# A change to a kernel

A Trainium2 kernel in raw Bass. Each change is traced through the code before it is run; then its result is given, and at the end why.

## The inputs

From the reference program:

~~~python
D_MODEL = 1024
BATCH = 1
SEQ = 512
DEPTH = 2
HEAD_DIM = 64
N_HEADS_A = D_MODEL // (2 * HEAD_DIM)
N_KV_GROUPS = 2
HEADS_PER_GROUP = N_HEADS_A // N_KV_GROUPS
A_WIDTH = N_HEADS_A * HEAD_DIM
KV_WIDTH = N_KV_GROUPS * HEAD_DIM
ROPE_DIM = HEAD_DIM // 4
ROPE_THETA = 500000.0
CMP_BLOCK = 32
CMP_STRIDE = 16
CMP_HIDDEN = 2 * HEAD_DIM
SEL_BLOCK = 64
SEL_TOPK = 16
WINDOW = 512
Q_CHUNK = 128
N_BRANCH = 3
CONV_WIDTH = 3
B_WIDTH = D_MODEL - A_WIDTH
P_IN = A_WIDTH + 6 * KV_WIDTH + N_BRANCH * N_HEADS_A + 3 * B_WIDTH
POOL_WINDOWS = (2, 4, 8, 16)
POOL_GROUP = D_MODEL // len(POOL_WINDOWS)
D_FF = 2816
N_EVEN = (DEPTH + 1) // 2
N_ODD = DEPTH // 2
EPS = 1e-6
NEG = -1e30
kernel_name = 'hybrid_nsa_shortconv_pool_macaron'
_drawn_inputs = setup_inputs
def setup_inputs(seed: int = 0) -> dict:
    key = jax.random.key(seed)
    ks = jax.random.split(key, 20)
    f32 = jnp.float32
    def nrm(k, shape, fan_in):
        return jax.random.normal(k, shape, f32) * (fan_in ** -0.5)
    def gain(k, shape):
        return 1.0 + 0.02 * jax.random.normal(k, shape, f32)
    x = jax.random.normal(ks[0], (BATCH, SEQ, D_MODEL), f32)
    positions = jnp.broadcast_to(jnp.arange(SEQ, dtype=jnp.int32), (BATCH, SEQ))
    return {
        'x': x,
        'positions': positions,
        'ffn_norm': gain(ks[1], (DEPTH, 2, D_MODEL)),
        'ffn_w_gate': nrm(ks[2], (DEPTH, 2, D_MODEL, D_FF), D_MODEL),
        'ffn_w_up': nrm(ks[3], (DEPTH, 2, D_MODEL, D_FF), D_MODEL),
        'ffn_w_down': nrm(ks[4], (DEPTH, 2, D_FF, D_MODEL), D_FF),
        'mix_norm': gain(ks[5], (DEPTH, D_MODEL)),
        'hyb_w_in': nrm(ks[6], (N_EVEN, D_MODEL, P_IN), D_MODEL),
        'hyb_q_norm': gain(ks[7], (N_EVEN, HEAD_DIM)),
        'hyb_k_norm': gain(ks[8], (N_EVEN, N_BRANCH, HEAD_DIM)),
        'hyb_cmp_pos': 0.02 * jax.random.normal(ks[9], (N_EVEN, 2, CMP_BLOCK, HEAD_DIM), f32),
        'hyb_cmp_w1': nrm(ks[10], (N_EVEN, 2, CMP_BLOCK * HEAD_DIM, CMP_HIDDEN), CMP_BLOCK * HEAD_DIM),
        'hyb_cmp_w2': nrm(ks[11], (N_EVEN, 2, CMP_HIDDEN, HEAD_DIM), CMP_HIDDEN),
        'hyb_conv_w': nrm(ks[12], (N_EVEN, CONV_WIDTH, B_WIDTH), CONV_WIDTH),
        'hyb_w_out': nrm(ks[13], (N_EVEN, A_WIDTH + B_WIDTH, D_MODEL), A_WIDTH + B_WIDTH),
        'pool_w': nrm(ks[14], (N_ODD, len(POOL_WINDOWS), POOL_GROUP, POOL_GROUP), POOL_GROUP),
        'pool_scale': 0.5 + 0.05 * jax.random.normal(ks[15], (N_ODD, D_MODEL), f32),
    }
def setup_inputs(seed=0):
    import zlib
    import numpy as np
    out = dict(_drawn_inputs(seed))
    spreads = {}
    factors = {'ffn_norm': 3.444,
     'hyb_q_norm': 8.0,
     'hyb_k_norm': 8.0,
     'hyb_cmp_pos': 8.0,
     'pool_scale': 8.0}
    for name, (base, spread) in spreads.items():
        noise = np.random.default_rng([zlib.crc32(name.encode()), seed]).standard_normal(out[name].shape)
        drawn = base * np.exp(spread * noise) if base else spread * noise
        out[name] = jnp.asarray(drawn.astype(out[name].dtype))
    for name, factor in factors.items():
        out[name] = (out[name] * factor).astype(out[name].dtype)
    return out
~~~

## The kernel

This version passes the check below. Parts that the changes do not touch are left out, as marked.

~~~python
from contextlib import ExitStack
import numpy as np
import concourse.bass as bass
from concourse import mybir
F32 = mybir.dt.float32
F32R = mybir.dt.float32r
BF16 = mybir.dt.bfloat16
I32 = mybir.dt.int32
ALU = mybir.AluOpType
ACT = mybir.ActivationFunctionType
AX_X = mybir.AxisListType.X
P = 128
# ... lines 13 to 16 left out
KF = F // P
KH2 = KF // 2
DH = 64
# ... lines 20 to 22 left out
NCP = 32
# ... lines 24 to 31 left out
FIRST, LAST = 2, KF // 2 - 1
STEPS = LAST - FIRST + 1
FORMS = 7
HALVES = STEPS - 1
TAIL_TILES = KF - 2 * HALVES
H = T // 2
WP = KD * P
UNITS = 8 + FORMS * STEPS + 2 * HALVES + KD
U_FFN = {0: 0}
U_MIX = U_FFN[0] + UNITS
U_LOOP = U_MIX + 6
U_OUT = U_LOOP + 16
U_FFN[1] = U_OUT + KD
U_FFN[2] = U_FFN[1] + UNITS
U_TAIL = U_FFN[2] + UNITS - 2
U_GROUP = (U_TAIL + 1, U_TAIL + 3, U_TAIL + 4, U_TAIL + 5)
U_FFN[3] = U_TAIL + 6
U_END = U_FFN[3] + UNITS
BLOCKS = [KD] * U_END
DMAS = [1] * U_END
STARTS = (0, U_MIX, U_FFN[2], U_FFN[3])
SLOT = [(n - max(at for at in STARTS if at <= n)) % 4 for n in range(U_END)]
W_AT = [n % 3 * WP for n in range(U_END)]
def u_form(ffn, s, m):
    return U_FFN[ffn] + 8 + (FORMS + 2) * (s - FIRST) + m
def u_half(ffn, h, i):
    return u_form(ffn, FIRST + h, FORMS + i)
def u_last(ffn, d):
    return u_form(ffn, LAST, FORMS + d) + (ffn == 2 and d == KD - 1)
FORM_OF = {u_form(ffn, s, m): (ffn, s, m) for ffn in range(4) for s in range(FIRST, LAST + 1) for m in range(FORMS)}
HALF_OF = {u_half(ffn, h, i): (ffn, h, i) for ffn in range(4) for h in range(HALVES) for i in range(2)}
LAST_OF = {u_last(ffn, d): (ffn, d) for ffn in range(4) for d in range(KD)}
MADE_AS = {3: 1, 4: 2, 2: 3, 5: 4}
def step_landed_by(ffn, s):
    each = 128 * len(range(FIRST + (s - FIRST) % 2, LAST + 1, 2)) + 32
    return ffn * each + 128 * ((s - FIRST) // 2 + 1)
def summed_by(ffn, s, count):
    return 16 * (4 * ((STEPS - 1) * ffn + s - FIRST - 1) + count)
def half_landed_by(ffn, h):
    return 32 * (HALVES * ffn + h + 1)
def last_landed_by(ffn, d):
    return step_landed_by(ffn, LAST - 1 if d < 4 else LAST) + 32
for ffn in range(4):
    for j in range(UNITS + (4 if ffn == 2 else 0)):
        n = U_FFN[ffn] + j
        if j >= 8:
            DMAS[n] = 0
    for d in range(KD):
        BLOCKS[u_last(ffn, d)] = TAIL_TILES
for n in U_GROUP:
    BLOCKS[n] = 4
for u in range(4):
    DMAS[U_LOOP + 4 * u] = 2
for u in range(KD):
    DMAS[U_OUT + u] = 3
def landed_by(n):
    return 16 * sum(DMAS[m] for m in range(n + 1) if SLOT[m] == SLOT[n])
XG_OF = {version: version for version in range(6)}
WINDOWS = (2, 4, 8, 16)
BAND_AT = (0, 129, 260, 395)
N_BAND = 538
SUMS_OF = {1: 1, 2: 2, 3: 3, 5: 4}
COPY_ORDER = (0, 1, 4, 3, 2, 5, 6, 7)
FIRST_ORDER = (1, 0, 2, 3, 4, 5, 6, 7)
STATS = ["x0", "x1", "ks", "kw", "q0", "q1", "q2", "kc", "q3", "x2", "x3", "x4", "x5"]
AUX = ["gains", "rows", "t_vs", "t_vw", "t_gates", "t_hid", "w2", "rot_kc", "t_vc"]
LAST_P = 23
ROTATED = {"ks": (0, 1), "kw": (1, 1), "q0": (0, 2), "q3": (0, 5)}
OUT_PARTS = ((0, 2), (2, 4), (4, 6), (6, 7))
# ... lines 101 to 108 left out
def shape_constants():
    c = np.zeros((P, N_CONST + 2 * N_BAND), np.float32)
    r = np.arange(P)
    c[:, C_ID:C_ID + P] = np.eye(P)
# ... lines 113 to 121 left out
    c[:, C_MASK:C_MASK + P] = np.where(r[None, :] > r[:, None], NEG, 0.0)
    n = np.arange(NCP)
    for q in range(NQ):
        bad = (16 * n[None, :] + 31 > q * P + r[:, None]) | (n[None, :] >= NC)
        c[:, C_CMASK + q * NCP:C_CMASK + (q + 1) * NCP] = np.where(bad, NEG, 0.0)
    c[:, C_VALID] = r >= 31
    c[:, C_SEL:C_SEL + 24] = r[:, None] % 32 == np.arange(24)[None, :]
    for g, w in enumerate(WINDOWS):
        later = np.arange(P - 1 + w)[None, :] - r[:, None]
        inside = (later >= 0) & (later < w)
        counts = np.minimum(np.arange(P - 1 + w) + 1, w)[None, :]
        for at, many in ((0, w), (N_BAND, counts)):
            c[:, N_CONST + at + BAND_AT[g]:N_CONST + at + BAND_AT[g] + P - 1 + w] = inside / many - (later == 0)
    return c
def circle_parts():
    out, rest = [], 2 * np.pi
    for bits in (9, 20):
        part = np.floor(rest * 2.0 ** bits) / 2.0 ** bits
        out.append(float(part))
        rest -= part
    return out + [float(np.float32(rest))]
PI_PARTS = circle_parts()
ROUND = 1.5 * 2.0 ** 23
# ... lines 145 to 148 left out
def build(nc, A, out):
    with ExitStack() as ctx:
        def sb(name, shape, dt=F32, where=ctx):
            return where.enter_context(nc.sbuf_tensor(name, shape, dt))
        def sem(name):
            return ctx.enter_context(nc.semaphore(name))
# ... lines 155 to 179 left out
        ang, turns, step_ = sin_t[:, 0:T], cos_t[:, 0:T], raw[:, 3, KH2 * P - T:KH2 * P]
# ... lines 181 to 278 left out
        angle_ready = sem("angle_ready")
# ... lines 280 to 312 left out
        c_max_step = sem("c_max_step")
        c_shifted = sem("c_shifted")
        c_total_step = sem("c_total_step")
        c_exp_done = sem("c_exp_done")
        c_sum_step = sem("c_sum_step")
        c_scale_ready = sem("c_scale_ready")
        c_p_scaled = sem("c_p_scaled")
        c_pt_done = sem("c_pt_done")
        c_pt_ready = sem("c_pt_ready")
        pt_by_act = sem("pt_by_act")
        pt_by_dve = sem("pt_by_dve")
        pv_done = sem("pv_done")
        o_hi_ready = sem("o_hi_ready")
        o_lo_ready = sem("o_lo_ready")
        band_landed = sem("band_landed")
        z_done = sem("z_done")
        z_by_act = sem("z_by_act")
        z_by_dve = sem("z_by_dve")
        band_done = sem("band_done")
        out_turned = sem("out_turned")
        out_copied = sem("out_copied")
        out_stored = sem("out_stored")
        step_landed = [sem(f"step_landed{b}") for b in range(2)]
        half_landed = sem("half_landed")
        mix_landed = sem("mix_landed")
        x_scaled = sem("x_scaled")
        t_step = sem("t_step")
        t_made = sem("t_made")
        xt_hi_ready = sem("xt_hi_ready")
        xt_lo_ready = sem("xt_lo_ready")
        s_made = sem("s_made")
        s_summed = sem("s_summed")
        negated = sem("negated")
        snapped = sem("snapped")
        added = sem("added")
        pair_scaled = sem("pair_scaled")
        last_scaled = sem("last_scaled")
        pair_silu = sem("pair_silu")
        pair_product = sem("pair_product")
        turn_hi_ready = sem("turn_hi_ready")
        turn_lo_ready = sem("turn_lo_ready")
        part_added = sem("part_added")
        ident = consts[:, C_ID:C_ID + P]
        ones = consts[:, C_ONE:C_ONE + P]
        block_ones = consts[:, C_BLK:C_BLK + P]
        rot = consts[:, C_ROT:C_ROT + P]
        freq = consts[:, C_FREQ:C_FREQ + 1]
        select = consts[:, C_SEL:C_SEL + 24]
        raw_flat = raw[:, :, :].rearrange("p s w -> p (s w)")
        s1 = raw_flat[:, 4 * WP:5 * WP]
        raw_c = scratch[:, :, :].rearrange("p s w -> p (s w)")
        def weight(w, n, first, end):
            return w[:, W_AT[n] + first:W_AT[n] + end]
        def step_at(s):
            return raw_flat[:, 0:4 * WP] if (s - FIRST) % 2 else raw_b[:, :]
        def last_at(half):
            return step_at(LAST - 1 + half)[:, 0:TAIL_TILES * 4 * P]
        def quarter_row(s, a, kh):
            return step_at(s)[:, (2 * a + kh) * WP:(2 * a + kh + 1) * WP]
        def quarter(s, a, kh):
            return as_form(quarter_row(s, a, kh))
        def as_form(w):
            return w.rearrange("p (m k f) -> p m k f", m=2, f=P)
# ... lines 376 to 395 left out
        def q_of(ffn, s):
            return STEPS * ffn + s - FIRST
# ... lines 398 to 443 left out
        def _(sp):
# ... lines 445 to 448 left out
            def load(n, i, *parts):
                at_least(sp, lo_ready, n - 3 + 4 * i)
                for dst, src in parts:
                    sp.dma_start(dst, src).then_inc(raw_landed[SLOT[n]], 16)
# ... lines 453 to 494 left out
            def load_last(ffn, half):
                sp.wait_ge(lo_ready, u_form(ffn, LAST - 1 + half, 6) + 1)
                w = A["ffn_w_down"][ffn // 2, ffn % 2][:, half * 4 * P:(half + 1) * 4 * P]
                each = TAIL_TILES // 2
                for part_ in range(2):
                    f = 2 * HALVES + part_ * each
                    sp.dma_start(last_at(half)[:, part_ * each * 4 * P:(part_ + 1) * each * 4 * P].rearrange("p (k c) -> p k c", k=each),
                                 blocks_of(w[f * P:(f + each) * P, :])).then_inc(step_landed[(LAST - 1 + half - FIRST) % 2], 16)
            def load_forms(ffn):
# ... lines 504 to 507 left out
                for s in range(FIRST + 2, LAST + 1):
# ... lines 509 to 584 left out
        def _(pe):
# ... lines 586 to 590 left out
            def stat(index, weights, source, cols_=T):
                at_least(pe, ms_ready, index)
                mm(ps_stat[:, 0:cols_], weights, source, start=True, stop=True).then_inc(stat_done, 1)
# ... lines 594 to 765 left out
            def last_round(ffn, version_out):
# ... lines 767 to 774 left out
                pe.wait_ge(turn_lo_ready, q_of(ffn, LAST))
# ... lines 776 to 779 left out
                pe.wait_ge(turn_lo_ready, q_of(ffn, LAST) + 1)
# ... lines 781 to 797 left out
            def run_ffn(ffn, version, version_out):
                up(ffn, version, 0, True)
                up(ffn, version, 1, False)
                for s in range(FIRST, LAST + 1):
                    for m in range(FORMS):
                        form(ffn, s, m)
                    if s < LAST:
# ... lines 805 to 833 left out
            def turn_values(name, count, source):
                aux_start(name)
                pe.wait_ge(proj_scaled, count)
                for q in range(NQ):
                    t = nc.tensor.transpose(ps_aux[:, q * P:(q + 1) * P], source[:, q * P:(q + 1) * P], ident)
# ... lines 839 to 1057 left out
                    pe.wait_ge(x_ready, KD * 4 + KD)
                for k in range(2):
                    mix(2, b, k)
            pe.wait_ge(lo_ready, U_GROUP[3] + 1)
            pe.wait_ge(xg_lo_ready, KD * XG_OF[4] + 7)
            for b in range(NQ - 1):
                mix(3, b, 0)
            token_sums()
            pe.wait_ge(ms_ready, STATS.index("x4") + 1)
            mix(2, NQ - 1, 0)
            mix(2, NQ - 1, 1).then_inc(unit_done, 1)
            mix(3, NQ - 1, 0)
            pe.wait_ge(xg_lo_ready, KD * XG_OF[4] + 8)
            for b in range(NQ):
                mix(3, b, 1).then_inc(z_done if b < NQ - 1 else unit_done, 1)
            pe.wait_ge(band_landed, 16 * 3)
            for d in range(KD):
                band_product(d)
            run_ffn(3, 5, 6)
        @block.scalar
        def _(act):
            def copy(dst, src):
                return nc.scalar.copy(dst, src)
            def split(n, i=0):
                n += 4 * i
                at_least(act, unit_done, n - 2)
                if n in FORM_OF:
                    ffn, s, m = FORM_OF[n]
                    if m in MADE_AS and s == FIRST:
                        act.wait_ge(s_made, 4 * ffn + MADE_AS[m])
                    elif m in MADE_AS:
                        act.wait_ge(s_summed, summed_by(ffn, s, MADE_AS[m]))
                    else:
                        act.wait_ge(step_landed[(s - FIRST) % 2], step_landed_by(ffn, s))
                elif n in HALF_OF:
                    act.wait_ge(half_landed, half_landed_by(*HALF_OF[n][:2]))
                elif n in LAST_OF:
                    ffn, d = LAST_OF[n]
                    act.wait_ge(step_landed[(LAST - 1 + d // 4 - FIRST) % 2], last_landed_by(ffn, d))
                elif n in U_GROUP:
                    act.wait_ge(mix_landed, 16 * 4)
                else:
                    act.wait_ge(raw_landed[SLOT[n]], landed_by(n))
                source, shaped = split_shapes(n)
                copy(shaped(weight(w_hi, n, 0, BLOCKS[n] * P)), source).then_inc(hi_ready, 1)
            def negate(ffn, s):
                act.wait_ge(step_landed[(s - FIRST) % 2], step_landed_by(ffn, s))
                a21 = quarter_row(s, 1, 0)
                nc.scalar.activation(a21, a21, ACT.Copy, scale=-1.0).then_inc(negated, 1)
                act.wait_ge(lo_ready, u_form(ffn, s - 1, 3) + 1)
                if s - 1 == FIRST:
                    act.wait_ge(s_made, 4 * ffn + 3)
                else:
                    act.wait_ge(s_summed, summed_by(ffn, s - 1, 3))
                nc.scalar.activation(s1, quarter_row(s, 1, 1), ACT.Copy, scale=-1.0).then_inc(negated, 1)
            def xg_high(d, gain):
                nc.scalar.activation(tile_of(xg_hi, d), tile_of(x_t, d), ACT.Copy,
                                     scale=cols[:, bass.ds(gain + d, 1)]).then_inc(xg_hi_ready, 1)
            def take_x(version, d, gain, odd=None):
                at_least(act, ss_step, KD * version + d - 1)
                act.wait_ge(x_ready, KD * version + d + 1)
                if gain is not None:
                    xg_high(d, gain)
                nc.scalar.activation(square_of(d % 2 if odd is None else odd), tile_of(x_t, d),
                                     ACT.Square).then_inc(sq_ready, 1)
            def sums_high(version):
                act.wait_ge(ss_step, KD * (version + 1))
                copy(ss_parts[:, 0, :], ss[:, :]).then_inc(ss_hi_ready, 1)
            def root(name, width, cols_=T, i=0):
                index = STATS.index(name) + i
                act.wait_ge(stat_done, index + 1)
                at_least(act, root_ready, index)
                query = name[0] == "q"
                nc.scalar.activation(ms[:, 0:cols_], ps_stat[:, 0:cols_], ACT.Sqrt, scale=1.0 if query else 1.0 / width,
                                     bias=eps_q_col if query else eps_col[:, :]).then_inc(ms_ready, 1)
            def scale_x(ffn, c, gain):
                x = x_t[:, :].rearrange("p (h k c) -> p h k c", h=2, k=4)
                for h in range(2):
                    for k in range(2):
                        at = gain + 4 * h + 2 * c + k
                        last = nc.scalar.activation(scaled_x(c)[:, h, k, :], x[:, h, 2 * c + k, :], ACT.Copy,
                                                    scale=cols[:, at:at + 1])
                last.then_inc(x_scaled, 1)
            def x_forms_high(ffn, c):
                act.wait_ge(t_made, 2 * ffn + c + 1)
                copy(quarters_of_x(xt_hi)[:, :, 2 * c:2 * c + 2, :], differences(c)).then_inc(xt_hi_ready, 1)
            def first_pairs(ffn):
                n, f = U_FFN[ffn], 4 * ffn
                def silu(u):
                    act.wait_ge(gate_scaled, f + u + 1)
                    nc.scalar.activation(work[:, u % 2, :], work[:, u % 2, :], ACT.Silu).then_inc(silu_ready, 1)
                def high(u):
                    act.wait_ge(a_ready, f + u + 1)
                    copy(tile_of(turn_hi, u), work[:, u % 2, :]).then_inc(act_hi_ready, 1)
                if ffn in (0, 3):
                    if ffn == 3:
                        silu(0)
                    x_forms_high(ffn, 0)
                    if ffn == 0:
                        silu(0)
                    else:
                        split(n + 6)
                    x_forms_high(ffn, 1)
                    if ffn == 0:
                        split(n + 5)
                        split(n + 6)
                    high(0)
# ... lines 1165 to 1170 stand in the diff
                    split(n + 5)
                    silu(0)
                    high(0)
                    split(n + 6)
# ... lines 1175 to 1186 stand in the diff
            def pair_of_silu(q):
                act.wait_ge(last_scaled, q + 1)
                nc.scalar.activation(pair_gu[:, 0, :, :], pair_gu[:, 0, :, :], ACT.Silu).then_inc(pair_silu, 1)
            def pair_high(ffn, s):
                at = turn_at(2 * s)
                act.wait_ge(pair_product, q_of(ffn, s) + 1)
                copy(turn_hi[:, at:at + 2 * T], work[:, :, :].rearrange("p a t -> p (a t)")).then_inc(turn_hi_ready, 1)
            def snapshot(ffn, s, m, dst):
                act.wait_ge(unit_done, u_form(ffn, s, m) + 1)
                copy(dst, ps_s[:, s % 2 + 2 * (m == 3), :].rearrange("p (m c) -> p m c", m=2)).then_inc(snapped, 1)
            def step(ffn, s):
                q, n = q_of(ffn, s), u_form(ffn, s, 0)
                if s > FIRST:
                    split(n + 2)
                if s == FIRST:
                    act.wait_ge(xt_lo_ready, 2 * ffn + 2)
                else:
                    act.wait_ge(pair_product, q)
                snapshot(ffn, s, 0, pair_gu[:, :, 0, H:T])
                if s == FIRST:
# ... lines 1207 to 1218 stand in the diff
                    split(n + 9)
                    pair_of_silu(q)
                    pair_high(ffn, s)
                    split(n + 10)
                if ffn == 0 and s == LAST - 2:
                    rope_tables()
                    nc.scalar.preload_act_table(ACT.Silu)
            def last_round(ffn, version_out, gain):
                pair_of_silu(q_of(ffn, LAST))
                split(u_last(ffn, 2))
                pair_high(ffn, LAST)
                for d in range(KD if ffn != 2 else KD - 2):
                    if d < KD - 1 and u_last(ffn, d) + 3 < U_END:
                        split(u_last(ffn, d) + 3)
                    if ffn < 3:
                        take_x(version_out, d, gain, d % 2)
            def square_tokens(h, q):
                act.wait_ge(x_landed[NQ * h + q], 16)
                at = NQ * h + q
                nc.scalar.activation(squared_tokens[at], x_in[:, q, h * T:(h + 1) * T], ACT.Square,
                                     accum_out=sums_t[:, at:at + 1]).then_inc(token_sq, 1)
            def first_high(d):
                if d == 0:
                    act.wait_ge(x_ready, 1)
                else:
                    act.wait_ge(x_turned, d + 1)
                nc.scalar.activation(tile_of(xg_hi, d), turned_banks[d] if d else tile_of(x_t, 0), ACT.Copy,
                                     scale=cols[:, R_FFN + d:R_FFN + d + 1]).then_inc(xg_hi_ready, 1)
# ... lines 1247 to 1251 left out
            def run_ffn(ffn, version, version_out, gain):
# ... lines 1253 to 1275 left out
                for s in range(FIRST, LAST + 1):
                    step(ffn, s)
                last_round(ffn, version_out, gain)
            def rope_tables():
# ... lines 1280 to 1284 left out
                nc.scalar.activation(turns, ang, ACT.Abs).then_inc(trig_ready, 1)
                nc.scalar.activation(sin_t[:, 0:T], ang, ACT.Sin).then_inc(trig_ready, 1)
                act.wait_ge(trig_ready, 2)
                nc.scalar.activation(cos_t[:, 0:T], turns, ACT.Sin, scale=-1.0,
# ... lines 1289 to 1305 left out
            def square(name, dst, src, i=0):
                act.wait_ge(stat_done, STATS.index(name) + i)
                nc.scalar.activation(dst, src, ACT.Square).then_inc(head_sq, 1)
# ... lines 1309 to 1322 left out
            def fetch_partner(name, i=0):
                slot_ = ROTATED[name][0]
                act.wait_ge(gained, head_tiles(name) + i)
                for g in range(2):
                    for low, high in ((0, 8), (8, 0)):
                        act.dma_start(partner[g * DH + low:g * DH + low + 8, slot_, :],
                                      work[g * DH + high:g * DH + high + 8, slot_, :]).then_inc(partner_landed[slot_], 16)
# ... lines 1330 to 1483 left out
        def _(dve):
            tt = nc.vector.tensor_tensor
            stt = nc.vector.scalar_tensor_tensor
            ts = nc.vector.tensor_scalar
            steps = [0]
            def then(ins):
                steps[0] += 1
                ins.then_inc(dve_step, 1)
                dve.wait_ge(dve_step, steps[0])
            def split(n, i=0):
                n += 4 * i
                dve.wait_ge(hi_ready, n + 1)
                source, shaped = split_shapes(n)
                tt(shaped(weight(w_lo, n, 0, BLOCKS[n] * P)), source, shaped(f32(weight(w_hi, n, 0, BLOCKS[n] * P))),
                   ALU.subtract).then_inc(lo_ready, 1)
            def sums_low(version):
                dve.wait_ge(ss_hi_ready, SUMS_OF[version])
                tt(ss_parts[:, 1, :], ss[:, :], f32(ss_parts[:, 0, :]), ALU.subtract).then_inc(ss_lo_ready, 1)
            def invert(name, dst, cols_=T, i=0):
# ... lines 1503 to 1505 left out
                nc.vector.reciprocal(dst, ms[:, 0:cols_]).then_inc(root_ready, 1)
            def xg_low(version, d, gain):
                dve.wait_ge(xg_hi_ready, KD * XG_OF[version] + d + 1)
                stt(tile_of(xg_lo, d), tile_of(x_t, d), cols[:, bass.ds(gain + d, 1)], f32(tile_of(xg_hi, d)),
                    ALU.mult, ALU.subtract).then_inc(xg_lo_ready, 1)
# ... lines 1511 to 1514 left out
            def x_forms(ffn, c):
# ... lines 1516 to 1521 left out
                tt(t[:, 0, :, :], b11, b12, ALU.subtract).then_inc(t_step, 1)
                tt(t[:, 2, :, :], b22, b12, ALU.subtract)
                dve.wait_ge(t_step, 2 * i + 1)
                stt(t[:, 1, :, :], t[:, 0, :, :], -1.0, b22, ALU.mult, ALU.subtract).then_inc(t_step, 1)
                dve.wait_ge(t_step, 2 * i + 2)
                tt(t[:, 3, :, :], b21, t[:, 1, :, :], ALU.add).then_inc(t_made, 1)
            def x_forms_low(ffn, c):
                dve.wait_ge(xt_hi_ready, 2 * ffn + c + 1)
                tt(quarters_of_x(xt_lo)[:, :, 2 * c:2 * c + 2, :], differences(c), f32(quarters_of_x(xt_hi)[:, :, 2 * c:2 * c + 2, :]),
                   ALU.subtract).then_inc(xt_lo_ready, 1)
            def sum_1(ffn):
                dve.wait_ge(step_landed[0], step_landed_by(ffn, FIRST))
                dve.wait_ge(lo_ready, U_FFN[ffn] + 8)
                stt(s1, quarter_row(FIRST, 1, 0), -1.0, quarter_row(FIRST, 1, 1), ALU.mult, ALU.subtract).then_inc(s_made, 1)
            def sum_3(ffn):
                dve.wait_ge(s_made, 4 * ffn + 1)
                a21 = quarter_row(FIRST, 1, 0)
                tt(a21, quarter_row(FIRST, 0, 0), a21, ALU.subtract).then_inc(s_made, 1)
            def sum_2(ffn):
# ... lines 1541 to 1543 left out
                tt(a11, a11, s1, ALU.add).then_inc(s_made, 1)
            def sum_4(ffn):
# ... lines 1546 to 1548 left out
                tt(a12, a12, quarter_row(FIRST, 0, 0), ALU.add).then_inc(s_made, 1)
            def first_pairs(ffn, version):
# ... lines 1551 to 1565 left out
                def low_of(u):
                    dve.wait_ge(act_hi_ready, f + u + 1)
                    tt(tile_of(turn_lo, u), work[:, u % 2, :], f32(tile_of(turn_hi, u)), ALU.subtract).then_inc(act_lo_ready, 1)
# ... lines 1569 to 1585 left out
                    invert("x5", rstd[:, :])
                    gate_of(0)
                    up_of(0)
                    x_forms(ffn, 0)
                    split(n + 5)
                    x_forms(ffn, 1)
                else:
                    sums_low(version)
                    split(n + 2)
                    x_forms(ffn, 0)
                    split(n + 3)
                    x_forms(ffn, 1)
                    invert(f"x{version}", rstd[:, :])
                    split(n + 4)
                    gate_of(0)
                    up_of(0)
                    split(n + 5)
                product_of(0)
                if ffn == 0:
                    positions()
                    angles()
                if ffn in (0, 3):
                    split(n + 6)
                    gate_of(1)
                    x_forms_low(ffn, 0)
                    up_of(1)
                    low_of(0)
                    product_of(1)
# ... lines 1614 to 1632 stand in the diff
                    gate_of(1)
                    up_of(1)
                    split(n + 6)
                    product_of(1)
                    x_forms_low(ffn, 1)
                    low_of(1)
                    split(n + 7)
                    gate_of(2)
                    sum_1(ffn)
                    sum_3(ffn)
                    up_of(2)
                    split(n + 8)
                    product_of(2)
                    sum_2(ffn)
                    low_of(2)
                    gate_of(3)
                    split(n + 9)
                    sum_4(ffn)
                    up_of(3)
                    split(n + 10)
                product_of(3)
                low_of(3)
            def in_halves(ap):
                return ap.rearrange("p (m c) -> p m c", m=2)
            def rstd_of(first, *shape):
                ap = rstd[:, first:first + H]
                for _ in shape:
                    ap = ap.unsqueeze(1)
                return ap.to_broadcast([P, *shape, H])
            def add_to(ffn, s, m, dst):
                dve.wait_ge(unit_done, u_form(ffn, s, m) + 1)
                dve.wait_ge(snapped, 3 * q_of(ffn, s) + {1: 1, 4: 3, 5: 2}[m])
                tt(dst, in_halves(ps_s[:, s % 2 + 2 * (m != 4), :]), dst, ALU.add).then_inc(added, 1)
# ... lines 1666 to 1673 left out
            def pair_low(ffn, s):
                at = turn_at(2 * s)
                dve.wait_ge(turn_hi_ready, q_of(ffn, s) + 1)
                tt(turn_lo[:, at:at + 2 * T], work[:, :, :].rearrange("p a t -> p (a t)"), f32(turn_hi[:, at:at + 2 * T]),
                   ALU.subtract).then_inc(turn_lo_ready, 1)
            def add_half(ffn, h, i):
# ... lines 1680 to 1683 left out
                for e in range(2):
                    x = tile_of(x_t, h % 2 * 4 + 2 * i + e)
                    stt(x, half_bank(2 * i + e), 0.5, x, ALU.mult, ALU.add).then_inc(part_added, 1)
            def step(ffn, s):
# ... lines 1688 to 1707 left out
                if s < LAST:
# ... lines 1709 to 1713 left out
            def last_round(ffn, version_out, gain):
                product(q_of(ffn, LAST))
                split(u_last(ffn, 2))
                pair_low(ffn, LAST)
# ... lines 1718 to 1729 left out
            def add_last(ffn, d):
# ... lines 1731 to 1733 left out
                for h in range(parts):
                    each = T // parts
                    x = x_t[:, d * T + h * each:d * T + (h + 1) * each]
                    stt(x, ps_y[:, d % 2, h * each:(h + 1) * each], 0.5, x, ALU.mult, ALU.add).then_inc(x_ready, 1)
# ... lines 1738 to 1744 left out
            def first_low(d):
                dve.wait_ge(xg_hi_ready, FIRST_ORDER.index(d) + 1)
                stt(tile_of(xg_lo, d), turned_banks[d] if d else tile_of(x_t, 0), cols[:, R_FFN + d:R_FFN + d + 1], f32(tile_of(xg_hi, d)),
                    ALU.mult, ALU.subtract).then_inc(xg_lo_ready, 1)
            def first_rstd():
# ... lines 1750 to 1752 left out
                tt(root_t, sums_t[:, 0:NQ], sums_t[:, NQ:2 * NQ], ALU.add).then_inc(ss_step, KD)
# ... lines 1754 to 1756 left out
                for q in range(NQ):
                    last = ts(work2[:, q * P:(q + 1) * P], ident, rstd_t[:, q:q + 1], None, ALU.mult)
# ... lines 1759 to 1762 left out
            def angles():
# ... lines 1764 to 1767 left out
                ts(ang, pos_f[:, :], freq, None, ALU.mult).then_inc(angle_ready, 1)
                dve.wait_ge(angle_ready, 1)
            def sum_squares():
                dve.wait_ge(sq_ready, KD * 5)
                then(tt(sq_tiles[:, 0:4, :], sq_tiles[:, 0:4, :], sq_tiles[:, 4:8, :], ALU.add))
                split(U_FFN[3] + 2)
                then(tt(sq_tiles[:, 0:2, :], sq_tiles[:, 0:2, :], sq_tiles[:, 2:4, :], ALU.add))
                tt(ss[:, :], sq_tiles[:, 0, :], sq_tiles[:, 1, :], ALU.add).then_inc(ss_step, KD)
            def run_ffn(ffn, version, version_out, gain):
                first_pairs(ffn, version)
                for s in range(FIRST, LAST + 1):
# ... lines 1779 to 1783 left out
            then(nc.vector.memset(half[:, :], float(np.pi / 2)))
# ... lines 1785 to 1796 left out
            def scaled(n, p, dst, src_rows=slice(0, P), i=0):
                dve.wait_ge(unit_done, n + 1 + 4 * i)
                bank = ps_y[:, 0, :] if p == LAST_P else ps_s[:, p % 4, :]
                tt(dst, bank[src_rows, :], rstd[src_rows, :], ALU.mult).then_inc(proj_scaled, 1)
            def gain_and_norm(name, gain, dst, cols_=T, i=0):
                dve.wait_ge(root_ready, STATS.index(name) + 1 + i)
                stt(dst, dst, cols[:, gain:gain + 1], ss[:, 0:cols_], ALU.mult, ALU.mult).then_inc(gained, 1)
            def rope(name, dst, i=0):
                slot_, count = ROTATED[name]
                turn_ = head_tiles(name) - (name == "q3")
                dve.wait_ge(partner_landed[slot_], 64 * count + 64 * i)
                dve.wait_ge(m1_ready, head_tiles(name) + i)
                tt(dst, partner[:, slot_, :], sin_t[:, 0:T], ALU.mult).then_inc(rope_step, 1)
                dve.wait_ge(rope_step, turn_ + i)
                tt(dst, dst, m1[:, :], ALU.add).then_inc(rope_ready, 1)
# ... lines 1812 to 1818 left out
            def gelu_argument():
# ... lines 1820 to 1823 left out
                then(tt(arg, x, x, ALU.mult))
                then(ts(arg, arg, 0.044715, 1.0, ALU.mult, ALU.add))
                tt(arg, arg, x, ALU.mult).then_inc(gelu_in, 1)
            def gelu_result():
                x, arg = hid[:, 0, :], hid[:, 1, :]
                dve.wait_ge(gelu_tanh, 1)
                then(stt(arg, arg, 1.0, x, ALU.add, ALU.mult))
                ts(x, arg, 0.5, None, ALU.mult).then_inc(hid_ready, 1)
# ... lines 1832 to 1860 left out
            ts(gates_in, gate[:, 0, :], 1.0, None, ALU.add).then_inc(aux_free, 1)
            dve.wait_ge(aux_free, AUX.index("t_gates") + 1)
            then(nc.vector.reciprocal(gates_in, gates_in))
            cmp_gates = gate[:, 1, 0:24].rearrange("p (h b) -> p h b", b=3)[:, :, 0]
            then(ts(cmp_gates, cmp_gates, consts[:, C_VALID:C_VALID + 1], None, ALU.mult))
            def project_four(b, i, extra=None):
# ... lines 1867 to 1871 left out
                for u in range(4):
# ... lines 1873 to 1883 left out
                    if u == 2:
# ... lines 1885 to 1890 left out
                        ts(y, v, conv_w(2), None, ALU.mult).then_inc(conv_step, 1)
                        dve.wait_ge(conv_step, 4 * b + 2 + 4 * i)
                        stt(y[:, 1:T], v[:, 0:T - 1], conv_w(1), y[:, 1:T], ALU.mult, ALU.add).then_inc(conv_step, 1)
                        dve.wait_ge(conv_step, 4 * b + 3 + 4 * i)
                        stt(y[:, 2:T], v[:, 0:T - 2], conv_w(0), y[:, 2:T], ALU.mult, ALU.add).then_inc(conv_step, 1)
# ... lines 1896 to 1914 left out
            def convolved_low(j, at):
                dve.wait_ge(ob_hi_ready, j + 1)
                tt(tile_of(ob_lo, j), at, f32(tile_of(ob_hi, j)), ALU.subtract).then_inc(ob_lo_ready, 1)
# ... lines 1918 to 1926 left out
            def kc_rope():
# ... lines 1928 to 1930 left out
                for g in range(2):
                    part = slice(g * NCP, (g + 1) * NCP)
                    s_at = sin_t[:, :].rearrange("p (n e) -> p n e", e=16)[:, 1:NCP + 1, 15]
                    last = tt(kc[:, part], ps_aux[:, part], s_at, ALU.mult)
# ... lines 1935 to 1940 left out
                for g in range(2):
                    rows_, part = slice(g * DH, (g + 1) * DH), slice(g * NCP, (g + 1) * NCP)
                    last = tt(keys_c[rows_, part], kc[rows_, part], kcm[rows_, 1, part], ALU.add)
                last.then_inc(rope_ready, 1)
            def maxima(j, s):
# ... lines 1946 to 1949 left out
                nc.vector.reduce_max(m[:, 0:2], ps_s[:, 2 * (s % 2):2 * (s % 2) + 2, 0:width], AX_X,
                                     negate=True).then_inc(negmax_ready, 1)
            def maxima_c(j):
# ... lines 1953 to 1955 left out
                tt(probs_c, scores_of_c, small_c[:, 4, :].unsqueeze(2).to_broadcast([P, 2 * NQ, NCP]),
                   ALU.subtract).then_inc(c_shifted, 1)
# ... lines 1958 to 1965 left out
            def scales(j, s):
# ... lines 1967 to 1972 left out
                ts(p, p, m[:, 4:5], gate[:, 1, at:at + 1], ALU.mult, ALU.mult).then_inc(scale_ready, 1)
# ... lines 1974 to 1979 left out
            def output_low(j, half_of):
                dve.wait_ge(o_hi_ready, 2 * j + half_of + 1)
                at = j * T + half_of * 2 * P
                tt(o_lo[:, at:at + 2 * P], ps_aux[:, half_of * 2 * P:(half_of + 1) * 2 * P], f32(o_hi[:, at:at + 2 * P]),
                   ALU.subtract).then_inc(o_lo_ready, 1)
# ... lines 1985 to 2013 left out
            for d in range(KD):
                split(U_OUT + d + 2)
                dve.wait_ge(unit_done, U_OUT + d + 1)
                tt(tile_of(x_t, d), ps_s[:, 2 + d % 2, :], tile_of(x_t, d), ALU.add).then_inc(x_ready, 1)
# ... lines 2018 to 2020 left out
            def scale_tokens(half, b):
                ts(z_t[:, b, half * T:(half + 1) * T], z_banks[half][b], rstd_t[:, b:b + 1], None,
                   ALU.mult).then_inc(z_by_dve, 1)
            def add_pooled(d):
                dve.wait_ge(band_done, d + 1)
                stt(tile_of(x_t, d), band_banks[d], cols[:, R_PSC + d:R_PSC + d + 1], tile_of(x_t, d), ALU.mult,
                    ALU.add).then_inc(x_ready, 1)
# ... lines 2028 to 2035 left out
            tt(ss[:, :], ss[:, :], square_of(KD - 1), ALU.add).then_inc(token_total, 1)
# ... lines 2037 to 2052 left out
            split(U_FFN[3] + 1)
            for d in range(3, KD):
                add_pooled(d)
                xg_low(5, d - 1, R_FFN + 24)
            xg_low(5, KD - 1, R_FFN + 24)
            run_ffn(3, 5, 6, None)
            end_low()
        @block.gpsimd
        def _(pool):
            tt = nc.gpsimd.tensor_tensor
            ts = nc.gpsimd.tensor_scalar
            steps = [0]
            def then(ins):
                steps[0] += 1
                ins.then_inc(pool_step, 1)
                pool.wait_ge(pool_step, steps[0])
            def sums(version, tiles=KD):
                for d in range(tiles):
                    pool.wait_ge(sq_ready, KD * (version - 1) + d + 1)
                    if d == 0:
                        at_least(pool, stat_done, STATS.index(f"x{version}"))
                        nc.gpsimd.tensor_copy(ss[:, :], square_of(d)).then_inc(ss_step, 1)
                    else:
                        pool.wait_ge(ss_step, KD * version + d)
                        tt(ss[:, :], ss[:, :], square_of(d), ALU.add).then_inc(ss_step, KD - d if d == tiles - 1 else 1)
            def cosine(name, slot_, i=0):
                pool.wait_ge(gained, head_tiles(name) + i)
                at_least(pool, rope_ready, head_tiles(name) - 1 + i)
# ... lines 2081 to 2113 stand in the diff
            nc.gpsimd.memset(ptc[:, :], 0.0)
            nc.gpsimd.memset(keys_c[:, :], 0.0)
            nc.gpsimd.memset(partner[:, :, :], 0.0)
            then(nc.gpsimd.memset(gate_w[:, :, :], 0.0))
            nc.gpsimd.memset(prob[:, :, :].rearrange("p c (g t) -> p c g t", g=2)[:, :, :, T - 1:TE], 0.0).then_inc(mix_zeroed, 1)
            pool.wait_ge(gate_w_landed, 16)
            tt(gate_w[:, :, 0:24], gate_raw[:, :, :], cols[:, R_MIX:R_MIX + KD].unsqueeze(2).to_broadcast([P, KD, 24]),
               ALU.mult).then_inc(gate_w_ready, 1)
            pool.wait_ge(trig_ready, 3)
            def blocks(c):
                pool.wait_ge(proj_scaled, 3 + c)
                pool.wait_ge(odd_ready, c + 1)
                e = prob[:, c, :].rearrange("p (g m b e) -> p g b m e", g=2, b=8, e=2)
                dst = qf[:, c * 2 * T:(c + 1) * 2 * T].rearrange("p (j g n) -> p g j n", g=2, n=NCP)
                for g in range(2):
                    for a in range(2):
                        at = R_POS + 16 * c + 8 * a
                        tt(dst[:, g, 8 * a:8 * a + 8, :], e[:, g, :, a:a + NCP, 0],
                           cols[:, at:at + 8].unsqueeze(2).to_broadcast([P, 8, NCP]), ALU.add).then_inc(blk_step, 1)
            cosine("ks", 0)
            blocks(0)
            blocks(1)
            cosine("kw", 1)
            with pool.Fori(0, 3) as i:
                cosine("q0", 0, i)
            pool.wait_ge(gained, head_tiles("kc"))
            for g in range(2):
                part = slice(g * NCP, (g + 1) * NCP)
                c_at = cos_t[:, :].rearrange("p (n e) -> p n e", e=16)[:, 1:NCP + 1, 15]
                last = tt(kcm[:, 1, part], kcv[:, 0, part], c_at, ALU.mult)
            last.then_inc(m1_ready, 1)
            cosine("q3", 0)
            def scale_second(j, s):
# ... lines 2147 to 2149 left out
                ts(p, p, small[:, s % 2, 5:6], gate[:, 1, j * 3 + c * 24 + 13 + of:j * 3 + c * 24 + 14 + of], ALU.mult,
# ... lines 2151 to 2155 left out
            def split_low(n):
                pool.wait_ge(hi_ready, n + 1)
                tt(weight(w_lo, n, 0, KD * P), raw[:, SLOT[n], 0:KD * P], f32(weight(w_hi, n, 0, KD * P)),
                   ALU.subtract).then_inc(lo_ready, 1)
# ... lines 2160 to 2166 left out
            def all_form_sums(ffn):
                for s in range(FIRST + 1, LAST + 1):
                    form_sums(ffn, s)
# ... lines 2170 to 2177 left out
def kernel(**inputs):
# ... lines 2179 to 2182 left out
    for name in _INS + ["consts"]:
        a = shape_constants() if name == "consts" else np.ascontiguousarray(inputs[name])
# ... lines 2185 to 2189 left out
~~~

## The check

Each version is built for the chip and then run in the instruction-level simulator with its race detector on. The run must end, and the outputs must be finite and agree with the reference within bounds. A version can fail by a data race, a semaphore race, a deadlock, NaN or inf, wrong values, a read of memory that it has not written, or a refusal by the build. The simulator fills memory that was never written with NaN and refuses most reads of bytes that still belong to an earlier tile. The race detector takes semaphore waits and drains, with what follows from them, as order. Queue order serves between TensorE's matmuls and transposes, except in the row-tile case below; on another engine it does not order a compute instruction's write after an earlier compute instruction's read, whatever the distance. It also counts as data races, when nothing orders them, two engines on one PSUM bank and 32-partition quadrant, reads included; two matmuls from different row tiles of one tiling mode into one bank and quadrant; and two Pool instructions in which different Q7 cores both read or both write the same 16 partitions, the cores being counted from each operand's start partition. A wait on an engine's compute instruction covers its earlier compute instructions. Most reads of SBUF or PSUM bytes last written under another tensor's name are refused, padding included.

## Change 1, to the kernel above

~~~diff
--- before.py
+++ after.py
@@ -1165,6 +1165,12 @@
                     silu(1)
                     split(n + 7)
                     high(1)
+                    split(n + 8)
+                    silu(2)
+                    split(n + 9)
+                    high(2)
+                    split(n + 10)
+                    silu(3)
                 else:
                     x_forms_high(ffn, 0)
                     x_forms_high(ffn, 1)
@@ -1175,12 +1181,12 @@
                     silu(1)
                     high(1)
                     split(n + 7)
-                silu(2)
-                split(n + 8)
-                high(2)
-                split(n + 9)
-                silu(3)
-                split(n + 10)
+                    silu(2)
+                    split(n + 8)
+                    high(2)
+                    split(n + 9)
+                    silu(3)
+                    split(n + 10)
             def last_high(ffn):
                 act.wait_ge(a_ready, 4 * ffn + 4)
                 copy(tile_of(turn_hi, 3), work[:, 1, :]).then_inc(act_hi_ready, 1)
@@ -1207,12 +1213,12 @@
                     last_high(ffn)
                 split(n + 3)
                 split(n + 4)
+                if s < LAST:
+                    negate(ffn, s + 1)
                 snapshot(ffn, s, 2, pair_gu[:, :, 0, 0:H])
                 split(n + 5)
                 snapshot(ffn, s, 3, pair_gu[:, :, 1, 0:H])
                 split(n + 6)
-                if s < LAST:
-                    negate(ffn, s + 1)
                 split(n + 7)
                 split(n + 8)
                 if s < LAST:
@@ -1614,19 +1620,19 @@
                     split(n + 7)
                     low_of(1)
                     x_forms_low(ffn, 1)
+                    split(n + 8)
                     gate_of(2)
-                    split(n + 8)
                     sum_1(ffn)
                     sum_3(ffn)
                     up_of(2)
+                    split(n + 9)
                     product_of(2)
                     sum_2(ffn)
                     low_of(2)
+                    split(n + 10)
                     gate_of(3)
-                    split(n + 9)
                     up_of(3)
                     sum_4(ffn)
-                    split(n + 10)
                 else:
                     x_forms_low(ffn, 0)
                     low_of(0)
@@ -2081,33 +2087,39 @@
                 tt(m1[:, :], work[:, slot_, :], cos_t[:, 0:T], ALU.mult).then_inc(m1_ready, 1)
             nc.gpsimd.memset(sin_t[:, T:TE], 0.0)
             then(nc.gpsimd.memset(cos_t[:, T:TE], 0.0))
-            def form_sums(ffn, s):
+            def angle_passes(many, part):
+                if part == 0:
+                    pool.wait_ge(angle_ready, 1)
+                    then(ts(turns, ang, 1.0 / (2 * np.pi * many), ROUND, ALU.mult, ALU.add))
+                    then(ts(turns, turns, ROUND, None, ALU.subtract))
+                else:
+                    then(ts(step_, turns, PI_PARTS[part - 1] * many, None, ALU.mult))
+                    then(tt(ang, ang, step_, ALU.subtract))
+            def form_sums(ffn, s, many=None):
                 q = (STEPS - 1) * ffn + s - FIRST - 1
                 def add(dst, source):
                     pool.dma_start(dst, source, accum_op=ALU.add).then_inc(s_summed, 16)
                 pool.wait_ge(negated, 2 * q + 2)
                 add(s1, quarter_row(s, 1, 0))
+                if many:
+                    angle_passes(many, 0)
                 pool.wait_ge(s_summed, summed_by(ffn, s, 1))
                 add(quarter_row(s, 1, 0), quarter_row(s, 0, 0))
+                if many:
+                    angle_passes(many, 1)
                 pool.wait_ge(s_summed, summed_by(ffn, s, 2))
                 pool.wait_ge(lo_ready, u_form(ffn, s, 0) + 1)
                 add(quarter_row(s, 0, 0), s1)
+                if many:
+                    angle_passes(many, 2)
                 pool.wait_ge(s_summed, summed_by(ffn, s, 3))
                 pool.wait_ge(lo_ready, u_form(ffn, s, 1) + 1)
                 add(quarter_row(s, 0, 1), quarter_row(s, 0, 0))
-            def turn_angles(many):
-                then(ts(turns, ang, 1.0 / (2 * np.pi * many), ROUND, ALU.mult, ALU.add))
-                then(ts(turns, turns, ROUND, None, ALU.subtract))
-                for part in PI_PARTS:
-                    then(ts(step_, turns, part * many, None, ALU.mult))
-                    then(tt(ang, ang, step_, ALU.subtract))
+                if many:
+                    angle_passes(many, 3)
             for s in range(FIRST + 1, LAST + 1):
-                form_sums(0, s)
+                form_sums(0, s, {FIRST + 1: 1024.0, FIRST + 2: 1.0}.get(s))
                 if s == FIRST + 2:
-                    pool.wait_ge(angle_ready, 1)
-                    turn_angles(1024.0)
-                if s == FIRST + 4:
-                    turn_angles(1.0)
                     ts(ang, ang, 3.1415925, -3.1415925, ALU.min, ALU.max).then_inc(turn_ready, 1)
             sums(1)
             nc.gpsimd.memset(vc_t[:, :], 0.0)
~~~

### Trace

1. The diff, in order.
 - Scalar `first_pairs`, ffn 0 and 3: the tail becomes split 8, silu 2, split 9, high 2, split 10, silu 3. It touches `hi_ready`, `w_hi`, `silu_ready` and `act_hi_ready`.
 - The old shared tail moves into the `else` branch, for ffn 1 and 2.
 - Scalar `step`: `negate(ffn, s + 1)` moves ahead of snapshots 2 and 3 and splits n+5 and n+6. It touches `s1`, a21 of step s+1, and `negated`.
 - Vector `first_pairs`, ffn 0 and 3: split 8 goes before `gate_of(2)`, split 9 before `product_of(2)`, split 10 before `gate_of(3)`.
 - Pool: the angle passes are cut into four parts inside `form_sums`, at s=3 (1024.0) and s=4 (1.0). They touch `ang`, `turns`, `step_`, `pool_step` and `angle_ready`. `turn_ready` now follows s=4.

2. Scalar tail for ffn 1 and 2. The old order after `split(n + 7)` was silu 2, split 8, high 2, split 9, silu 3, split 10. The `else` text repeats it exactly, so nothing changes there.

3. ffn 0, U=0. Do the two engines block each other?
 - Vector `split(8)` waits `hi_ready` 9. Scalar `split(8)` follows high 1, which needs product 1 (already issued), and waits `unit_done` 6, meaning units 0 to 5. Form 0 is not in `MADE_AS`, so otherwise only `step_landed[0]` is needed.
 - The PE bank waits are left out. With four rotating banks unit 5 needs `up_of(0)`; with two it needs `up_of(1)`. Both precede.
 - Scalar silu 2 waits `gate_scaled` 3, from `gate_of(2)`, which vector issues right after split 8. That one moves on.

4. Vector `split(9)` waits `hi_ready` 10. Scalar `split(9)` comes after silu 2 and waits `unit_done` 7. Unit 6 needs at worst `gate_of(2)`, already before split 9. Vector `product_of(2)` then takes silu 2, which scalar has issued, and high 2 takes `a_ready` 3.

5. Vector `split(10)` now precedes `gate_of(3)` and `up_of(3)`. Is it a cycle?
 - Scalar `split(10)` is form 2, `MADE_AS[2]` = 3, so it waits `s_made` 3. The increments come from sum_1, sum_3 and sum_2, all before split 10.
 - It also waits `unit_done` 8, so unit 7 must finish. Its bank is freed by `up_of(1)` or, with two banks, `up_of(2)`, both earlier.
 - Scalar silu 3 sits after split 10 and waits `gate_scaled` 4, and vector reaches `gate_of(3)` once split 10 has its `hi_ready` 11. No cycle closes. For ffn 3 the offsets are the same.

6. Weight slots. Unit 10 uses `10 % 3` = 1, as unit 7 did. Vector overwrites `w_lo` there only after `hi_ready` 11, which scalar raised after `unit_done` 8. PE has finished unit 7. Units 8 and 9 reduce to units 5 and 6 with `unit_done` 6 and 7. These writes are ordered.

7. In-place sums. `sum_2` rewrites a11, the source of form 0; `sum_4` rewrites a12, the source of form 1. The opening waits of both are left out, but split 8 still precedes sum_2 and split 9 still precedes sum_4, so every `lo_ready` value they could need is already producible. Split 10 reads a11 after sum_2, through the `s_made` 3 to `hi_ready` 11 chain. `sum_4` only reads a11.

8. `negate(ffn, s + 1)` earlier. Its second half waits `lo_ready >= u_form(ffn, s, 3) + 1`, then writes `s1`.
 - Form 3 (count 1) reads `s1`. Scalar's own read in split n+3 is covered because vector's `lo_ready` follows `hi_ready`. The third sum reads `s1`, covered by `s_made` 4·ffn+3 or `summed_by(ffn, s, 3)`. First trip, ffn 0, s=2: `lo_ready` 12 and `s_made` 3. At s=3: `lo_ready` 21 and `s_summed` 48. At s=9: `lo_ready` 75 and `s_summed` 16·(4·6+3) = 432.

9. Can those waits hang now that snapshots 2 and 3 come after?
 - Vector's step lines are left out. `add_to` needs `snapped` 3q+1 for m=1 (snapshot 0, earlier), 3q+2 for m=5 and 3q+3 for m=4. The last two also wait `unit_done` past forms 5 and 4, and PE cannot reach those before `lo_ready` of form 3. So neither add can sit ahead of vector's split of form 3.
 - The pool's third sum waits `negated` 2q+2 (raised one step earlier), the earlier sums, and `lo_ready` of form 0. None depends on a snapshot.

10. a21 of step s+1 waits `step_landed`. That buffer held step s-1, whose forms are all split by then. The middle `sp` loads are left out; only a load waiting for forms 5 or 6 of step s would turn this into a cycle, and the printed `load_last` has that kind of wait only for the final buffers, for example `u_form(ffn, LAST - 1, 6) + 1`. At s=9 the needed step 10 uses the buffer of step 8, so that printed wait does not concern it. No printed line forms a cycle.

11. Does delaying snapshots expose PSUM? The same `snapped` increments occur in the same sequence, 3q+1, 3q+2, 3q+3, since negate increments `negated` only. Values seen by existing waits keep their meaning.

12. Pool angles: do they hit live bytes? `step_` is `raw[:, 3, 896:1408]`, flat 5120 to 5632 with rows of 1408. `s1` is 4096 to 5120, odd steps are 0 to 4096, both disjoint from it. Slot 3 loads cover columns 0 to 1024, so 896 to 1024 overlap unit 7's weights. `step_` is first written after `negated` 2 at s=3, and scalar raised that after `lo_ready` 12, past unit 7's `lo_ready` 8. Ordered.

13. Pool arithmetic. s=3 runs part 0, then `PI_PARTS[0]`, `[1]`, `[2]`; s=4 repeats with 1.0. Each goes through `then`, so `pool_step` orders every pair. Part 0 waits `angle_ready` 1, raised after `product_of(0)` on vector and independent of pool sums. The clamp runs after the s=4 parts, then `turn_ready`; scalar's tables are built at s = LAST-2 = 8. Operation order and constants equal the old ones. The DMAs issued between touch neither `ang` nor `turns`. Pool operands are all SBUF.

14. Weighing. No printed line leaves a cycle, an unordered access or an altered value. The riskiest new placement is the write of `s1` before snapshots 2 and 3, closed by `act.wait_ge(lo_ready, u_form(ffn, s - 1, 3) + 1)` with the third-sum wait. The residual doubt is the unprinted load order. The forecast is that the version should pass.

Verdict before the run: it passes the check (chance of passing: 86 in 100).

### Result

The version failed with a semaphore race.

~~~text
SemaphoreRace: Pool (I-17679) increments semaphore 221:s_summed from 64 to 80 and is not ordered after Activation (I-12428)'s wait for it >= 64, which can be met by Pool (I-17673) (incremented it to 64) and also by this update: on hardware the wait may pass after either.
~~~

## Trying a fix

`summed_by(0, 3, 4)` is 64: Activation's I-12428 is the wait in `split(n + 5)` at step 3, since `MADE_AS[5]` is 4. Pool's I-17673 is the fourth add of `form_sums(0, 3)`; I-17679, raising 64 to 80, is the first add at s=4. That add waits only for `negated` 4. Before the change, `negate(0, 4)` followed `split(n + 5)`, so the add came after the wait. Moving `negate(ffn, s + 1)` ahead of it removed that order, and `form_sums` does not wait for its previous fourth add before it issues the first add. A repair must order the first add after that add's count. A wait in `form_sums` does so for every step and ffn and keeps the early negate; moving `negate` back would undo the change.

~~~diff
--- before.py
+++ after.py
@@ -2101,4 +2101,6 @@
                     pool.dma_start(dst, source, accum_op=ALU.add).then_inc(s_summed, 16)
                 pool.wait_ge(negated, 2 * q + 2)
+                if q:
+                    pool.wait_ge(s_summed, summed_by(ffn, s, 0))
                 add(s1, quarter_row(s, 1, 0))
                 if many:
~~~

At s=4 `summed_by(0, 4, 0)` is 64, so the update to 80 follows the increments that Activation's wait counts; the other three adds already wait for their predecessors. The new wait needs only a DMA that Pool has already issued, so it adds no cycle, and `if q` skips the very first add. Remaining risk is a second fault hidden behind this one, perhaps in the left-out load or vector order; a pass is more likely. Chance of passing: 85 in 100.

The patched version passed the check.

The pass confirms the cause, and the added wait cures the fault; the patched version was not run on a chip. `negate` stays early; given up is the overlap of a step's first add with the previous fourth add. "A repair must order the first add after that add's count" is too strong: ordering it after Scalar's wait also serves. "would undo the change" is false: moving `negate` back undoes one hunk.

## Why change 1 failed

By the race detector's rule, an increment that a wait did not count is safe when ordered after the wait or after the increments that the wait counted. `negate`'s old place, behind `split(n + 5)`, supplied the first order. The Trainium skill's DMA page says that engine completions of a later DMA can fill the count before an earlier one has landed, so form 5 could be split from a partly summed quarter on a chip.

The trace in hindsight. Step 9 stopped short. It noted "`negated` 2q+2 (raised one step earlier)" and tested this only for a cycle. It did not ask which Pool increment that wait releases, or what Scalar still had to wait for on `s_summed`.

Step 11 looked only at `snapped` and `negated` and concluded that "existing waits keep their meaning". The moved `negated` releases `add(s1, quarter_row(s, 1, 0))`, which increments the semaphore of the wait still pending in `split(n + 5)`. Setting `summed_by(0, 3, 4)` beside the next step's first increment would have shown the race in the printed code.

Step 8 computed counts for the third sum and never reached the fourth. Its figures 12, 21, 75, 48 and 432 recount correctly. Step 14's claim that no printed line leaves an unordered access falls with this. Step 13's account of the angle passes is not contradicted by the runs.

To carry over. When a signal that releases another engine's increments of a semaphore is moved earlier past waits on that semaphore, list each wait it passes and check that every increment the wait does not count is still ordered after the wait, or after the increments that the wait counts. Either order is enough.
